# A change to a kernel

A Trainium2 kernel in Tile for eight cores. Each change is traced through the code before it is run; then its result is given, and at the end why.

## The inputs

From the reference program:

~~~python
D_MODEL = 1024
BATCH = 1
SEQ = 256
DEPTH = 1
N_ATTN_HEADS = 8
ATTN_HEAD_DIM = 64
ATTN_WIDTH = N_ATTN_HEADS * ATTN_HEAD_DIM
MOBA_BLOCK = 256
MOBA_TOPK = 3
Q_BLOCK = 128
GMLP_GROUPS = 8
GMLP_GROUP_DIM = 64
GMLP_WIDTH = GMLP_GROUPS * GMLP_GROUP_DIM
GMLP_CHUNK = 128
IN_SPLITS = (ATTN_WIDTH, 2 * ATTN_WIDTH, 3 * ATTN_WIDTH,
             3 * ATTN_WIDTH + GMLP_WIDTH, 3 * ATTN_WIDTH + 2 * GMLP_WIDTH,
             3 * ATTN_WIDTH + 2 * GMLP_WIDTH + D_MODEL)
IN_COLS = 3 * ATTN_WIDTH + 2 * GMLP_WIDTH + 2 * D_MODEL
PEER_HEADS = 8
PEER_N_KEYS = 128
PEER_N_EXPERTS = PEER_N_KEYS * PEER_N_KEYS
PEER_QUERY_DIM = 256
PEER_HALF = PEER_QUERY_DIM // 2
PEER_TOPK = 16
PEER_TOKEN_BLOCK = 128
ALPHA = float((2.0 * DEPTH) ** 0.25)
BETA = float((8.0 * DEPTH) ** -0.25)
LN_EPS = 1e-5
kernel_name = 'moba_gmlp_peer_deepnorm_adaln_block'
_drawn_inputs = setup_float32
def setup_float32(seed: int = 0) -> dict:
    key = jax.random.key(0)
    ks = jax.random.split(key, 24)
    L, D = DEPTH, D_MODEL
    nrm = lambda k, shape, s: jax.random.normal(k, shape, jnp.float32) * s
    return {
        'x': nrm(ks[0], (BATCH, SEQ, D), 1.0),
        'c': nrm(ks[1], (BATCH, D), 1.0),
        'w_cond': nrm(ks[2], (L, D, 6 * D), 0.2 * D ** -0.5),
        'b_cond': nrm(ks[3], (L, 6 * D), 0.01),
        'w_in': nrm(ks[4], (L, D, IN_COLS), D ** -0.5),
        'w_attn_up': nrm(ks[5], (L, ATTN_WIDTH, D), ATTN_WIDTH ** -0.5),
        'w_gmlp_up': nrm(ks[6], (L, GMLP_WIDTH, D), GMLP_WIDTH ** -0.5),
        'w_out': nrm(ks[7], (L, D, D), BETA * D ** -0.5),
        'sgu_ln_g': 1.0 + nrm(ks[8], (L, GMLP_GROUPS, GMLP_GROUP_DIM), 0.02),
        'sgu_ln_b': nrm(ks[9], (L, GMLP_GROUPS, GMLP_GROUP_DIM), 0.02),
        'w_spatial': nrm(ks[10], (L, GMLP_GROUPS, GMLP_CHUNK, GMLP_CHUNK), 0.5 * GMLP_CHUNK ** -0.5),
        'b_spatial': 1.0 + nrm(ks[11], (L, GMLP_GROUPS, GMLP_CHUNK), 0.02),
        'ln1_g': 1.0 + nrm(ks[12], (L, D), 0.02),
        'ln1_b': nrm(ks[13], (L, D), 0.02),
        'w_peer_q': nrm(ks[14], (L, D, PEER_HEADS * PEER_QUERY_DIM), D ** -0.5),
        'peer_sub_keys': nrm(ks[15], (L, PEER_HEADS, 2, PEER_N_KEYS, PEER_HALF), PEER_HALF ** -0.5),
        'peer_u': nrm(ks[16], (L, PEER_N_EXPERTS, D), D ** -0.5),
        'peer_v': nrm(ks[17], (L, PEER_N_EXPERTS, D), BETA),
        'ln2_g': 1.0 + nrm(ks[18], (L, D), 0.02),
        'ln2_b': nrm(ks[19], (L, D), 0.02),
    }
def setup_float32(seed=0):
    import zlib
    import numpy as np
    out = dict(_drawn_inputs(seed))
    spreads = {}
    factors = {'sgu_ln_g': 15.884,
     'sgu_ln_b': 17.181,
     'b_spatial': 3.417,
     'ln2_g': 24.55,
     'ln2_b': 23.992}
    for name, (base, spread) in spreads.items():
        noise = np.random.default_rng([zlib.crc32(name.encode()), seed]).standard_normal(out[name].shape)
        drawn = base * np.exp(spread * noise) if base else spread * noise
        out[name] = __import__('jax').numpy.asarray(drawn.astype(out[name].dtype))
    for name, factor in factors.items():
        out[name] = (out[name] * factor).astype(out[name].dtype)
    return out
def setup_inputs():
    return {k: jnp.asarray(v).astype(jnp.bfloat16) for k, v in setup_float32(0).items()}
~~~

## The kernel

This version passes the check below.

~~~python
import ml_dtypes
import numpy as np
from concourse import mybir, bass
AX = ("core_a", "core_b", "hbm")
RG = [list(range(8))]
BF = mybir.dt.bfloat16
H = mybir.dt.float16
F32 = mybir.dt.float32
I32 = mybir.dt.int32
ALU = mybir.AluOpType
ACT = mybir.ActivationFunctionType
X_AXIS = mybir.AxisListType.X
ALPHA = float(2.0 ** 0.25)
EPS = 1e-5
NC = 60
def input_shard_spec():
    return {
        "c": (None, AX),
        "w_cond": (None, AX, None),
        "w_attn_up": (None, None, AX),
        "w_gmlp_up": (None, None, AX),
        "sgu_ln_g": (None, AX, None),
        "sgu_ln_b": (None, AX, None),
        "w_spatial": (None, AX, None, None),
        "b_spatial": (None, AX, None),
        "w_out": (None, AX, None),
        "w_peer_q": (None, None, AX),
        "peer_sub_keys": (None, AX, None, None, None),
        "peer_u": (None, AX, None),
        "peer_v": (None, AX, None),
    }
def _bias():
    q = np.arange(128)
    bias = np.full((8, 128, 384), -1e30, np.float32)
    for h in range(8):
        sl = 2.0 ** -(h + 1)
        for tile, off, nk in ((0, 0, 128), (1, 128, 256)):
            t = q[:, None] + 128 * tile
            k = np.arange(nk)[None, :]
            bias[h, :, off:off + nk] = np.where(t >= k, -sl * (t - k), -1e30)
    return bias.astype(ml_dtypes.bfloat16)
def _codes():
    code = [b for b in range(16)]
    code += [a * 16 + b for a in (1, 2, 3) for b in range(8)]
    code += [a * 16 + b for a in (4, 5, 6, 7) for b in range(3)]
    code += [a * 16 for a in range(8, 16)]
    assert len(code) == NC
    need = {a * 16 + b for a in range(16) for b in range(16) if (a + 1) * (b + 1) <= 16}
    assert need <= set(code)
    return code
def _consts():
    p = np.arange(128)
    ident = np.eye(128, dtype=np.float32)
    selm = (np.arange(136)[None, :] == 7 + 8 * (p[:, None] % 16)).astype(np.float32)
    qm = np.where(p[:, None] // 8 == p[None, :] // 8, 1.0 / 1024, 0.0).astype(np.float32)
    cd = np.broadcast_to(np.array(_codes(), dtype=np.float32), (128, NC))
    f = np.concatenate([selm, qm, cd], axis=1).astype(ml_dtypes.bfloat16)
    return ident.astype(ml_dtypes.bfloat16), f
def kernel(tc, ins, outs):
    nc = tc.nc
    V, S, G, T, Y = nc.vector, nc.scalar, nc.gpsimd, nc.tensor, nc.sync
    out = outs[0]
    id_np, cf_np = _consts()
    bias_t = nc.inline_tensor(_bias(), name="alibi_bias")
    id_t = nc.inline_tensor(id_np, name="const_id")
    cf_t = nc.inline_tensor(cf_np, name="const_f")
    SYNC = mybir.DependencyInfo(mybir.DependencyClass.Sync, mybir.DependencyReason.DATA)
    def after(inst, other):
        tc.add_manual_dep(inst.ins, other.ins.name, SYNC, reason="issue order of bulk loads")
        return inst
    from contextlib import ExitStack
    with ExitStack() as es:
        P1 = es.enter_context(tc.sbuf_pool(name="persist", bufs=1))
        UR = es.enter_context(tc.sbuf_pool(name="uraw", bufs=7))
        OH = es.enter_context(tc.sbuf_pool(name="oh", bufs=2))
        PSA = es.enter_context(tc.psum_pool(name="psa", bufs=2))
        PSW = es.enter_context(tc.psum_pool(name="psw", bufs=1))
        PSU = es.enter_context(tc.psum_pool(name="psu", bufs=2))
        PSB = es.enter_context(tc.psum_pool(name="psb", bufs=3))
        def sb(name, shape, dt, tag=None):
            return P1.tile(shape, dt, name=name, tag=tag or name)
        def ps(name, shape, dt=F32):
            return PSA.tile(shape, dt, name=name, tag="psa")
        def psu(name, shape, dt=F32):
            return PSU.tile(shape, dt, name=name, tag="psu")
        def psb(name, shape, dt=F32):
            return PSB.tile(shape, dt, name=name, tag="psb")
        modp1 = sb("modp1", [128, 16], F32)
        modp2 = [sb(f"modp2{j}", [128, (8, 24)[j]], F32) for j in range(2)]
        modr1 = sb("modr1", [128, 8, 16], F32)
        modr2 = [sb(f"modr2{j}", [128, 8, (8, 24)[j]], F32) for j in range(2)]
        cat = sb("cat", [128, 256], H)
        catr = sb("catr", [128, 8, 256], H)
        mrg = sb("mrg", [128, 256], H)
        h2 = sb("h2", [128, 8, 32], H)
        h2r = sb("h2r", [128, 8, 8, 32], H)
        info = [sb(f"info{h}", [48, 128], H) for h in range(2)]
        infor = [sb(f"infor{h}", [128, 3, 16], H) for h in range(2)]
        gs = [sb("gs0", [128, 8, 16, 16], H)]
        gr = [sb(f"gr{h}", [128, 8, 16, 16], H) for h in range(2)]
        pp = [sb(f"pp{h}", [128, 1024], H) for h in range(2)]
        pr0 = gr[0][:].rearrange("p s a b -> p (s a b)")[:, 0:1024].rearrange("p (s d) -> p s d", s=8)
        pr1 = [sb(f"pr1{i}", [128, n], H) for i, n in enumerate((512, 384, 128))]
        fin = [sb(f"fin{h}", [128, 128], BF) for h in range(2)]
        finr = [sb(f"finr{h}", [64, 8, 256], BF) for h in range(2)]
        shared = [modr1, catr, h2r] + modr2 + infor + gr + pr1 + finr
        cT = sb("cT", [128, 1], BF)
        S.dma_start(out=cT[:], in_=ins["c"][0].unsqueeze(1))
        x_sb = sb("x_sb", [128, 2, 1024], BF, "xw0")
        xd = ins["x"][0]
        Y.dma_start(out=x_sb[:, 0, :], in_=xd[0:128, :])
        Y.dma_start(out=x_sb[:, 1, :], in_=xd[128:256, :])
        wc = sb("wc", [128, 6144], BF, "big")
        S.dma_start(out=wc[:, 0:2048], in_=ins["w_cond"][0][:, 0:2048])
        identb = sb("identb", [128, 128], BF)
        Y.dma_start(out=identb[:], in_=id_t[:, :])
        vrow = sb("vrow", [16, 128], BF)
        Y.dma_start(out=vrow[:], in_=ins["b_cond"][0][0:2048].rearrange("(a p) -> a p", p=128))
        pid = Y.partition_id()
        wsrc = sb("wsrc", [128, 512], H)
        V.memset(wsrc[:], 0.0)
        onesb = sb("onesb", [1, 64], BF)
        G.memset(onesb[:], 1.0)
        negh = sb("negh", [128, 2], F32)
        G.memset(negh[:], -0.5)
        epst = sb("epst", [128, 1], F32)
        G.memset(epst[:], EPS)
        onesm = sb("onesm", [128, 128], BF)
        G.memset(onesm[:], 1.0 / 1024)
        ones1 = sb("ones1", [128, 128], BF)
        G.memset(ones1[:], 1.0)
        scr = sb("scr", [128, 1], F32)
        def rsqrt(o, v, n):
            V.tensor_scalar(o, v, EPS, None, op0=ALU.add)
            G.tensor_tensor(o, o, negh[:, 0:n], op=ALU.pow)
        cc = es.enter_context(tc.collective(replica_groups=RG, shared_outs=[t[:] for t in shared], sems=24))
        sem = cc.sems
        nx = [0]
        def xchg(dst, src, **kw):
            k = nx[0]
            nx[0] += 1
            inc = cc.remote_dma_broadcast_einops(dst, src, remote_sem=sem[k], **kw)
            cc.wait_inc(sem[k], inc, acquire=[dst])
        es.enter_context(tc.manual_schedule(engines={mybir.EngineType.PE, mybir.EngineType.DVE, mybir.EngineType.Activation, mybir.EngineType.Pool, mybir.EngineType.SP}))
        S.activation(scr[:], epst[:], ACT.Gelu)
        cth = sb("cth", [128, 1], F32)
        S.activation(cth[:], cT[:], ACT.Tanh, scale=0.5)
        cs = sb("cs", [128, 1], H)
        pwm = PSW.tile([128, 512], F32, name="pwm")
        def warm(n):
            for _ in range(n):
                T.matmul(pwm[:], wsrc[:, 0:128], wsrc[:], start=True, stop=True)
        for _ in range(5):
            T.matmul(pwm[:], wsrc[:, 0:128], x_sb[:, 1, 0:512], start=True, stop=True)
        vt_ps = psu("vt_ps", [128, 16], BF)
        T.transpose(vt_ps[:], vrow[:], identb[0:16, 0:16])
        vt8 = sb("vt8", [128, 48], F32)
        vg = sb("vg", [128, 16], F32)
        win = ins["w_in"][0].rearrange("(k p) c -> p k c", p=128)
        wqk = sb("wqk", [128, 8, 128], BF, "wqkd")
        wgu = sb("wgu", [128, 8, 64], BF)
        wvg = sb("wvg", [128, 8, 128], BF, "wvg_sE")
        wga = sb("wga", [128, 8, 128], BF, "wga_gt2r")
        wgg = sb("wgg", [128, 8, 128], BF, "wgg_x1z")
        Y.dma_start(out=wvg[:, :, 0:64], in_=win[:, :, bass.ds(pid * 64 + 1024, 64)])
        Y.dma_start(out=wvg[:, :, 64:128], in_=win[:, :, bass.ds(pid * 64 + 2048, 64)])
        xn = sb("xn", [128, 2, 1024], H, "xw1")
        st = sb("st", [128, 2, 2, 6], F32)
        mv = sb("mv", [128, 2, 2], F32)
        rs = sb("rs", [128, 2], F32)
        def xstats(i):
            for j in range(2):
                V.bn_stats(st[:, i, j, :], x_sb[:, i, 512 * j:512 * j + 512])
        def xaggr(i):
            V.bn_aggr(mv[:, i, :], st[:, i].rearrange("p a b -> p (a b)"))
            rsqrt(rs[:, i:i + 1], mv[:, i, 1:2], 1)
        def xnorm(i):
            V.tensor_scalar(xn[:, i, :], x_sb[:, i, :], mv[:, i, 0:1], rs[:, i:i + 1], op0=ALU.subtract, op1=ALU.mult)
        identh = sb("identh", [128, 128], H)
        xstats(0)
        nb = sb("nb", [128, 1], F32)
        V.scalar_tensor_tensor(cs[:], cth[:], 1.0, cT[:], op0=ALU.add, op1=ALU.mult)
        xaggr(0)
        G.tensor_scalar(nb[:], mv[:, 0, 0:1], rs[:, 0:1], -1.0, op0=ALU.mult, op1=ALU.mult)
        S.activation(xn[:, 0, :], x_sb[:, 0, :], ACT.Identity, scale=rs[:, 0:1], bias=nb[:])
        xstats(1)
        V.bn_aggr(mv[:, 1, :], st[:, 1].rearrange("p a b -> p (a b)"))
        V.tensor_scalar(vt8[:, 0:16], vt_ps[:], 0.125, None, op0=ALU.mult)
        rsqrt(rs[:, 1:2], mv[:, 1, 1:2], 1)
        V.tensor_scalar(vt8[:, 8:16], vt8[:, 8:16], 0.125, None, op0=ALU.add)
        pm1 = psu("pm1", [128, 16])
        for j in range(16):
            pm1_mm = T.matmul(pm1[:, j:j + 1], wc[:, 128 * j:128 * j + 128], cs[:], start=True, stop=True)
        warm(1)
        mp1 = V.scalar_tensor_tensor(modp1[:], pm1[:], 0.5, vt8[:, 0:16], op0=ALU.mult, op1=ALU.add)
        xchg(modr1[:], modp1[:], repeat="R p f -> S p R f")
        V.tensor_copy(identh[:], identb[:])
        xnorm(1)
        Y.dma_start(out=wqk[:, :, 0:64], in_=win[:, :, bass.ds(pid * 64, 64)])
        after(Y.dma_start(out=wqk[:, :, 64:128], in_=win[:, :, bass.ds(pid * 64 + 512, 64)]), mp1)
        wsp = sb("wsp", [128, 128], BF)
        Y.dma_start(out=wsp[:], in_=ins["w_spatial"][0, 0])
        bias = sb("bias", [128, 384], BF)
        Y.dma_start(out=bias[:], in_=bias_t[bass.ds(pid, 1), :, :].rearrange("a p f -> p (a f)"))
        bsp = sb("bsp", [1, 128], BF)
        sgb = sb("sgb", [128, 2, 64], BF)
        Y.dma_start(out=bsp[:], in_=ins["b_spatial"][0])
        Y.dma_start(out=wgu[:], in_=win[:, :, bass.ds(pid * 64 + 1536, 64)])
        Y.dma_start(out=wga[:], in_=win[:, :, bass.ds(pid * 128 + 2560, 128)])
        Y.dma_start(out=sgb[:, 0, :], in_=ins["sgu_ln_g"][0].broadcast_to([128, 64]))
        Y.dma_start(out=sgb[:, 1, :], in_=ins["sgu_ln_b"][0].broadcast_to([128, 64]))
        Y.dma_start(out=wgg[:], in_=win[:, :, bass.ds(pid * 128 + 3584, 128)])
        def load_wc(j):
            return Y.dma_start(out=wc[:, 2048 + 1024 * j:3072 + 1024 * j], in_=ins["w_cond"][0][:, 2048 + 1024 * j:3072 + 1024 * j])
        load_wc(0)
        wup = sb("wup", [128, 8, 128], BF, "wup_s2")
        Y.dma_start(out=wup[0:64], in_=ins["w_attn_up"][0].rearrange("(r p) c -> p r c", p=64))
        Y.dma_start(out=wup[64:128], in_=ins["w_gmlp_up"][0].rearrange("(r p) c -> p r c", p=64))
        xo = sb("xo", [32, 1024], BF)
        Y.dma_start(out=xo[:], in_=xd[bass.ds(pid * 32, 32), :])
        vraw = sb("vraw", [128, 6, 8], BF)
        Y.dma_start(out=vraw[:, 0:4, :], in_=ins["b_cond"][0][2048:6144].rearrange("(m p k) -> p m k", m=4, k=8))
        Y.dma_start(out=vraw[:, 4, :], in_=ins["ln1_g"][0].rearrange("(p k) -> p k", k=8))
        Y.dma_start(out=vraw[:, 5, :], in_=ins["ln1_b"][0].rearrange("(p k) -> p k", k=8))
        xb = [psb("xt0", [128, 2, 256], H), psb("xt1", [128, 2, 256], H), psu("xt2", [128, 2, 256], H), psu("xt3", [128, 1, 256], H), psb("xt4", [128, 1, 256], H)]
        xt = [xb[k // 2][:, k % 2] for k in range(6)] + [xb[3][:, 0], xb[4][:, 0]]
        for i in range(2):
            for k in range(8):
                T.transpose(xt[k][:, 128 * i:128 * i + 128], xn[:, i, 128 * k:128 * k + 128], identh[:])
        wspm = sb("wspm", [128, 128], BF)
        G.affine_select(wspm[:], wsp[:], pattern=[[-1, 128]], compare_op=ALU.is_ge, fill=0.0, base=0, channel_multiplier=1)
        ms1 = sb("ms1", [128, 16], F32)
        V.tensor_reduce(ms1[:], modr1[:].rearrange("p r c -> p c r"), axis=X_AXIS, op=ALU.add)
        hT = sb("hT", [128, 8, 256], H, "hTgs")
        for k in range(8):
            if k in (0, 1, 4, 5, 6):
                V.tensor_scalar(hT[:, k, :], xt[k], ms1[:, 8 + k:9 + k], ms1[:, k:k + 1], op0=ALU.mult, op1=ALU.add)
            else:
                S.activation(hT[:, k, :], xt[k], ACT.Identity, bias=ms1[:, k:k + 1], scale=ms1[:, 8 + k:9 + k])
        pvg = ps("pvg", [128, 2, 128])
        pqk = ps("pqk", [128, 256])
        KO = (0, 2, 1, 3, 4, 5, 6, 7)
        for n, k in enumerate(KO):
            for i in range(2):
                T.matmul(pvg[:, i, :], hT[:, k, 128 * i:128 * i + 128], wvg[:, k, :], start=(n == 0 and i == 0), stop=(n == 7), skip_group_check=True)
        for n, k in enumerate(KO):
            T.matmul(pqk[:], wqk[:, k, :], hT[:, k, :], start=(n == 0), stop=(n == 7))
        def zmm(po, w, ks=range(8)):
            for k in ks:
                T.matmul(po, w[:, k, :], hT[:, k, :], start=(k == 0), stop=(k == 7))
        pS = [psb(f"pS{i}", [128, 256]) for i in range(2)]
        QT = ((0, 128), (128, 256))
        for i, (o, n) in enumerate(QT):
            T.matmul(pS[i][:, 0:n], identb[:], bias[:, o:o + n], start=True, stop=False)
        pwt = psu("pwt", [128, 128], BF)
        T.transpose(pwt[:], wspm[:], identb[:])
        pgu = psu("pgu", [128, 256])
        zmm(pgu[64:128, :], wgu, range(3))
        gv = sb("gv", [128, 2, 64], F32)
        S.activation(gv[:], pvg[:, :, 64:128], ACT.Gelu)
        S.activation(scr[:], epst[:], ACT.Exp)
        st2 = sb("st2", [128, 2, 6], F32)
        mv2 = sb("mv2", [128, 2, 2], F32)
        rs2 = sb("rs2", [128, 2], F32)
        vv = sb("vv", [128, 2, 64], H)
        vvb = sb("vvb", [128, 2, 64], H)
        for i in range(2):
            V.bn_stats(st2[:, i, :], gv[:, i, :])
        qT = sb("qT", [64, 256], H)
        kT = sb("kT", [64, 256], H)
        vsb = sb("vsb", [128, 2, 64], H)
        wspT = sb("wspT", [128, 128], BF)
        V.tensor_scalar(qT[:], pqk[0:64, :], 0.125, None, op0=ALU.mult)
        V.tensor_copy(kT[:], pqk[64:128, :])
        V.tensor_copy(vsb[:], pvg[:, :, 0:64])
        V.tensor_copy(wspT[:], pwt[:])
        for i in range(2):
            V.bn_aggr(mv2[:, i, :], st2[:, i, :])
        rsqrt(rs2[:], mv2[:, :, 1], 2)
        for i, (o, n) in enumerate(QT):
            T.matmul(pS[i][:, 0:n], qT[:, 128 * i:128 * i + 128], kT[:, 0:n], start=False, stop=True)
        zmm(pgu[64:128, :], wgu, range(3, 8))
        pr_ = sb("pr_", [128, 384], F32)
        prb = sb("prb", [128, 384], H)
        mx = sb("mx", [128, 2], F32)
        sm = sb("sm", [128, 2], F32)
        ptp = [psb(f"ptp{i}", [128, n // 128, 128], H) for i, (o, n) in enumerate(QT)]
        ptb = sb("ptb", [128, 3, 128], H)
        for i, (o, n) in enumerate(QT):
            V.tensor_reduce(mx[:, i:i + 1], pS[i][:, 0:n], axis=X_AXIS, op=ALU.max, negate=True)
            S.activation(pr_[:, o:o + n], pS[i][:, 0:n], ACT.Exp, bias=mx[:, i:i + 1], accum_out=sm[:, i:i + 1])
        S.activation(scr[:], epst[:], ACT.Gelu)
        guT = sb("guT", [128, 256], F32)
        S.activation(guT[64:128, :], pgu[64:128, :], ACT.Gelu)
        def soft(i):
            o, n = QT[i]
            V.reciprocal(sm[:, i:i + 1], sm[:, i:i + 1])
            V.tensor_scalar(prb[:, o:o + n], pr_[:, o:o + n], sm[:, i:i + 1], None, op0=ALU.mult)
            for b in range(n // 128):
                j = o // 128 + b
                T.transpose(ptp[i][:, b, :], prb[:, 128 * j:128 * j + 128], identh[:])
        sg = sb("sg", [128, 2, 256], H)
        pgate = ps("pgate", [128, 256])
        def vvn(i):
            V.tensor_scalar(vv[:, i, :], gv[:, i, :], mv2[:, i, 0:1], rs2[:, i:i + 1], op0=ALU.subtract, op1=ALU.mult)
        psv = psu("psv", [128, 256])
        for i in range(2):
            T.matmul(psv[64:128, 128 * i:128 * i + 128], onesb[:], bsp[:], start=(i == 0), stop=False, skip_group_check=True)
        zmm(pgate[:], wga, range(3))
        soft(0)
        vvn(0)
        vvn(1)
        zmm(pgate[:], wga, range(3, 8))
        soft(1)
        pgate2 = psb("pgate2", [128, 256])
        V.tensor_tensor(vv[:], vv[:], sgb[:, 0:1, :].broadcast_to([128, 2, 64]), op=ALU.mult)
        V.tensor_copy(ptb[:, 0:1], ptp[0][:])
        V.tensor_tensor(vvb[:], vv[:], sgb[:, 1:2, :].broadcast_to([128, 2, 64]), op=ALU.add)
        V.tensor_copy(ptb[:, 1:3], ptp[1][:])
        for i in range(2):
            T.matmul(psv[64:128, 128 * i:128 * i + 128], vvb[:, i, :], wspT[:], start=False, stop=(i == 1), skip_group_check=True)
        pat = ps("pat", [64, 256])
        T.matmul(pat[:, 0:128], vsb[:, 0, :], ptb[:, 0, :], start=True, stop=True)
        T.matmul(pat[:, 128:256], vsb[:, 0, :], ptb[:, 1, :], start=True, stop=False)
        T.matmul(pat[:, 128:256], vsb[:, 1, :], ptb[:, 2, :], start=False, stop=True)
        V.tensor_tensor(cat[64:128, :], psv[64:128, :], guT[64:128, :], op=ALU.mult)
        xchg(catr[64:128], cat[64:128, :], repeat="R p f -> S p R f")
        cat_s = S.copy(cat[0:64, :], pat[:])
        xchg(catr[0:64], cat[0:64, :], repeat="R p f -> S p R f")
        wout = sb("wout", [128, 1024], BF, "wv")
        after(Y.dma_start(out=wout[:], in_=ins["w_out"][0]), cat_s)
        urs = {}
        VT = ((0,), (5,), (6,), (7,), (11,), (12, 13), (14, 15))
        vset = sum(VT, ())
        u_gate = [None]
        def u_dma(**kw):
            r = Y.dma_start(**kw)
            if u_gate[0] is not None:
                after(r, u_gate[0])
            return r
        def u_load(il):
            g0 = [g for g in VT if il in g]
            n = len(g0[0]) if g0 else 1
            t = UR.tile([128, 1024], BF, name="ur", tag="ur") if n == 1 else sb("ur2", [128, 1024 * n], BF, {12: "xw1", 14: "xw0"}[il])
            if not g0:
                urs[il] = t[:]
                return Y.dma_start(out=t[:], in_=ins["peer_u"][0][128 * il:128 * il + 128, :])
            for i in range(n):
                urs[il + i] = t[:, 1024 * i:1024 * i + 1024]
            for a in range(4):
                r = u_dma(out=t[32 * a:32 * a + 32].rearrange("p (g d) -> p g d", d=256),
                                in_=ins["peer_u"][0][128 * il:128 * il + 128 * n, 256 * a:256 * a + 256].rearrange("(g j) d -> j g d", j=32))
            return r
        def u_vt(il):
            V.transpose(uT[:, il].rearrange("p k e -> p (k e)").bitcast(F32).rearrange("p (b g j) -> p b g j", b=4, g=4),
                        urs[il].bitcast(F32).rearrange("p (g i b) -> p b g i", g=4, b=4))
        def u_st(il, k):
            if il not in vset:
                return uT[:, il, k, :]
            return uT[:, il].rearrange("p k e -> p (k e)").rearrange("p (b e two) -> p b e two", b=4, two=2)[:, k // 2, :, k % 2]
        vm = vt8[:, 16:48]
        G.tensor_scalar(vm, vraw[:, 0:4, :].rearrange("p m k -> p (m k)"), 0.125, None, op0=ALU.mult)
        for lo in (0, 16):
            G.tensor_scalar(vm[:, lo:lo + (16 if lo else 8)], vm[:, lo:lo + (16 if lo else 8)], 0.125, None, op0=ALU.add)
        G.tensor_copy(vg[:], vraw[:, 4:6, :].rearrange("p m k -> p (m k)"))
        zmm(pgate2[:], wgg)
        S.activation(sg[:, 0, :], pgate[:], ACT.Tanh, scale=0.5)
        S.activation(sg[:, 1, :], pgate2[:], ACT.Tanh, scale=0.5)
        mods = sb("mods", [128, 32], F32)
        def mod_send(g):
            lo, hi = ((0, 8), (8, 32))[g]
            pm2 = (psb if g else ps)("pm2", [128, hi - lo])
            for j in range(lo, hi):
                T.matmul(pm2[:, j - lo:j - lo + 1], wc[:, 1024 * (2 + j // 8) + j % 8:1024 * (3 + j // 8):8], cs[:], start=True, stop=True)
            r = V.scalar_tensor_tensor(modp2[g][:], pm2[:], 0.5, vt8[:, 16 + lo:16 + hi], op0=ALU.mult, op1=ALU.add)
            xchg(modr2[g][:], modp2[g][:], repeat="R p f -> S p R f")
            return r
        def mod_recv(g):
            lo, hi = ((0, 8), (8, 32))[g]
            V.tensor_reduce(mods[:, lo:hi], modr2[g][:].rearrange("p r c -> p c r"), axis=X_AXIS, op=ALU.add)
        after(load_wc(1), mod_send(0))
        load_wc(2)
        load_wc(3)
        u_load(0)
        def mat(nm, col):
            m = sb(nm, [128, 8, 32], H)
            G.tensor_copy(m[:], col.unsqueeze(2).broadcast_to([128, 8, 32]))
            return m
        g1m = mat("g1m", vg[:, 0:8])
        b1m = mat("b1m", vg[:, 8:16])
        x1z = sb("x1z", [128, 8, 2, 16, 4], H, "wgg_x1z")
        G.memset(x1z[:], 0.0)
        id32 = sb("id32", [128, 64], H)
        G.tensor_tensor(id32[:], identh[:, 0:64], identh[:, 64:128], op=ALU.add)
        G.tensor_tensor(id32[:, 0:32], id32[:, 0:32], id32[:, 32:64], op=ALU.add)
        nmask = sb("nmask", [128, 2, 128], I32)
        G.iota(nmask[:], pattern=[[0, 2], [1, 128]], base=0, channel_multiplier=0)
        aidx = sb("aidx", [128, 16, 16], H)
        G.iota(aidx[:], pattern=[[1, 16], [0, 16]], base=0, channel_multiplier=0, allow_small_or_imprecise_dtypes=True)
        iotax = sb("iotax", [128, 128, 8], H)
        G.iota(iotax[:], pattern=[[1, 128], [0, 8]], base=0, channel_multiplier=0, allow_small_or_imprecise_dtypes=True)
        pxo = psu("pxo", [128, 8, 32], BF)
        for k in range(8):
            T.transpose(pxo[:, k, :], xo[:, k::8], identb[0:32, 0:32])
        xoT = sb("xoT", [128, 8, 32], H)
        S.activation(xoT[:], pxo[:], ACT.Copy, scale=ALPHA)
        S.preload_act_table_set("natural_log_exp_and_others")
        pG = psb("pG", [128, 256])
        pA = psb("pA", [128, 256])
        for r in range(8):
            T.matmul(pG[:], wup[64:128, r, :], catr[64:128, r, :], start=(r == 0), stop=(r == 7))
        for r in range(8):
            T.matmul(pA[:], wup[0:64, r, :], catr[0:64, r, :], start=(r == 0), stop=(r == 7))
        warm(2)
        m1 = sb("m1", [128, 256], H)
        m2 = sb("m2", [128, 256], H)
        V.scalar_tensor_tensor(m2[:], sg[:, 1, :], 1.0, pG[:], op0=ALU.add, op1=ALU.mult)
        V.scalar_tensor_tensor(m1[:], sg[:, 0, :], 1.0, pA[:], op0=ALU.add, op1=ALU.mult)
        V.tensor_tensor(mrg[:], m1[:], m2[:], op=ALU.add)
        mod_recv(0)
        gt1h = sb("gt1h", [128, 8], F32)
        V.tensor_scalar(gt1h[:], mods[:, 0:8], 0.5, None, op0=ALU.mult)
        po = gs[0][:].rearrange("p s a b -> p s (a b)").rearrange("p s (k t) -> p s k t", k=8)
        por = gr[1][:].rearrange("p s a b -> p s (a b)").rearrange("p s (k t) -> p s k t", k=8)
        for q in range(4):
            pop = (psb if q % 2 == 0 else ps)("pop", [128, 2, 256])
            for j in range(2):
                T.matmul(pop[:, j, :], wout[:, 2 * q + j::8], mrg[:], start=True, stop=True)
            for j in range(2):
                k = 2 * q + j
                o, i = po[:, :, k, :], pop[:, j, :].rearrange("p (s t) -> p s t", s=8)
                if q % 2 == 0:
                    V.tensor_scalar(o, i, gt1h[:, k:k + 1], None, op0=ALU.mult)
                else:
                    S.activation(o, i, ACT.Copy, scale=gt1h[:, k:k + 1])
            if q % 2:
                xchg(por[:, :, 2 * q - 2:2 * q + 2, :], po[:, :, 2 * q - 2:2 * q + 2, :], rearrange="R p S k t -> S p R k t")
        mp_op = mod_send(1)
        after(u_load(1), mp_op)
        u_load(2)
        u_load(3)
        u_load(4)
        wq = sb("wq", [128, 8, 256], BF)
        uT = sb("uT", [128, 16, 8, 128], BF)
        pts = {}
        def u_tr(il):
            pts[il] = psu("upt", [128, 8, 128], BF)
            for k in range(8):
                T.transpose(pts[il][:, k, :], urs[il][:, k::8], identb[:])
        def u_ev(il, E):
            if E == "V":
                V.tensor_copy(uT[:, il], pts[il][:])
            else:
                S.copy(uT[:, il], pts[il][:])
        u_vt(0)
        warm(1)
        pO = [psb(f"pO{g}", [128, 4, 32]) for g in range(2)]
        for g in range(2):
            T.matmul(pO[g][:], identh[:], xoT[:, 4 * g:4 * g + 4, :], start=True, stop=False)
            for r in range(8):
                T.matmul(pO[g][:], identh[:], por[:, r, 4 * g:4 * g + 4, :], start=False, stop=(r == 7))
        def bc(v, n=8):
            return v.unsqueeze(2).broadcast_to([128, n, 32])
        def bcm(v):
            return v.unsqueeze(1).broadcast_to([128, 8, 32])
        def ln_T(nm, y, o, g, b, parts, after_mm):
            sq = sb(nm + "_sq", [128, 8, 32], BF)
            pst = ps(nm + "_st", [128, 32])
            pse = ps(nm + "_se", [128, 32])
            for lo, hi in parts(sq):
                for k in range(lo, hi):
                    T.matmul(pst[:], onesm[:], y[:, k, :], start=(k == 0), stop=(k == 7))
                for k in range(lo, hi):
                    T.matmul(pse[:], onesm[:], sq[:, k, :], start=(k == 0), stop=(k == 7))
            after_mm()
            mu2 = sb(nm + "_mu2", [128, 32], F32)
            muh = sb(nm + "_muh", [128, 32], H)
            va = sb(nm + "_va", [128, 32], F32)
            rd = sb(nm + "_rd", [128, 32], H)
            t = sb(nm + "_t", [128, 8, 32], H)
            hv = (slice(0, 4), slice(4, 8))
            S.activation(mu2[:], pst[:], ACT.Square)
            V.tensor_tensor(va[:], pse[:], mu2[:], op=ALU.subtract)
            S.activation(va[:], va[:], ACT.Ln, bias=epst[:])
            S.activation(rd[:], va[:], ACT.Exp, scale=-0.5)
            V.tensor_copy(muh[:], pst[:])
            for s_ in hv:
                V.tensor_tensor(t[:, s_], y[:, s_], bcm(muh[:])[:, s_], op=ALU.subtract)
            for s_ in hv:
                V.tensor_tensor(t[:, s_], t[:, s_], g[:, s_], op=ALU.mult)
            for s_ in hv:
                V.tensor_tensor(t[:, s_], t[:, s_], bcm(rd[:])[:, s_], op=ALU.mult)
            return [V.tensor_tensor(o[:, s_], t[:, s_], b[:, s_], op=ALU.add) for s_ in hv]
        yy = sb("yy", [128, 8, 32], H)
        def y1_parts(sq):
            for g in range(2):
                sl = slice(4 * g, 4 * g + 4)
                (S.copy if g else V.tensor_copy)(yy[:, sl], pO[g][:])
                S.activation(sq[:, sl], pO[g][:], ACT.Square)
                yield 4 * g, 4 * g + 4
        def y2_parts(sq):
            for g in range(2):
                sl = slice(4 * g, 4 * g + 4)
                V.tensor_tensor(sq[:, sl], yy[:, sl], yy[:, sl], op=ALU.mult)
                yield 4 * g, 4 * g + 4
        def mid1():
            u_tr(1)
            u_tr(2)
            warm(1)
        sc2m, sh2m = sb("sc2m", [128, 8, 32], H), sb("sh2m", [128, 8, 32], H)
        gt2c = sb("gt2c", [128, 8], H)
        ln_T("l1", yy[:], yy[:], g1m[:], b1m[:], y1_parts, mid1)
        Y.dma_start(out=wq[:], in_=ins["w_peer_q"][0].rearrange("(p k) c -> p k c", k=8))
        keys = sb("keys", [128, 2, 128], BF)
        Y.dma_start(out=keys[:], in_=ins["peer_sub_keys"][0, 0].rearrange("c n h -> n c h"))
        u_load(5)
        u_ev(1, "S")
        gt2r = sb("gt2r", [128, 2, 512], H, "wga_gt2r")
        def mid2():
            mod_recv(1)
            G.tensor_copy(gt2c[:], mods[:, 24:32])
            G.tensor_copy(sc2m[:], mods[:, 16:24].unsqueeze(2).broadcast_to([128, 8, 32]))
            G.tensor_copy(sh2m[:], mods[:, 8:16].unsqueeze(2).broadcast_to([128, 8, 32]))
            for c in range(4):
                G.tensor_copy(x1z[32 * c:32 * c + 32, :, :, :, c], yy[32 * c:32 * c + 32].rearrange("p k (h t) -> p k h t", h=2))
            u_tr(3)
            for d in range(2):
                for k in range(8):
                    T.matmul(pgt[d][:, k::8], gt2c[:, k:k + 1].broadcast_to([128, 128]), identh[:, 64 * d:64 * d + 64], start=True, stop=True)
        pgt = [psb(f"pgt{d}", [128, 512]) for d in range(2)]
        h2_op = ln_T("l2", yy[:], h2[:], sc2m[:], sh2m[:], y2_parts, mid2)
        for g in range(2):
            xchg(h2r[:, :, 4 * g:4 * g + 4, :], h2[:, 4 * g:4 * g + 4, :], repeat="R p k t -> S p R k t")
        u_ev(2, "S")
        u_ev(3, "S")
        u_tr(4)
        u_ev(4, "S")
        S.activation(scr[:], epst[:], ACT.Gelu)
        pkt = ps("pkt", [128, 2, 128], BF)
        for c in range(2):
            T.transpose(pkt[:, c, :], keys[:, c, :], identb[:])
        warm(4)
        kyT = sb("kyT", [128, 2, 128], BF)
        V.tensor_copy(kyT[:], pkt[:])
        u_vt(5)
        u_gate[0] = h2_op[1]
        u_load(6)
        u_gate[0] = None
        u_load(7)
        cf = sb("cf", [128, 264 + NC], BF)
        Y.dma_start(out=cf[:], in_=cf_t[:, :])
        for il in (8, 9, 10, 11, 12):
            u_load(il)
        g2b2 = sb("g2b2", [128, 2, 128], BF)
        for j, nm in enumerate(("ln2_g", "ln2_b")):
            Y.dma_start(out=g2b2[:, j, :], in_=ins[nm][0].rearrange("(c d) -> c d", c=8).unsqueeze(0).broadcast_to([16, 8, 128]))
        u_load(14)
        vw = sb("vw", [128, 16, 1024], BF, "wv")
        vq = [(d, q) for d in range(2) for q in range(4)]
        def v_load(n, gate=None):
            for _ in range(n):
                d, q = vq.pop(0)
                x = Y.dma_start(out=vw[:, 4 * q:4 * q + 4, 512 * d:512 * d + 512],
                                in_=ins["peer_v"][0][512 * q:512 * q + 512, 512 * d:512 * d + 512].rearrange("(a p) d -> p a d", p=128))
                if gate is not None:
                    after(x, gate)
                    gate = None
        v_load(2)
        cdi = sb("cdi", [128, 2, NC], I32)
        G.tensor_copy(cdi[:], cf[:, 264:264 + NC].unsqueeze(1).broadcast_to([128, 2, NC]))
        selm = cf[:, 0:136]
        qm = sb("qm", [128, 128], F32)
        G.tensor_copy(qm[:], cf[:, 136:264])
        h2v = h2r[:].rearrange("p r k (h t) -> p k h r t", h=2)
        pqT = sb("pqT", [128, 2, 256], H)
        ga = sb("ga", [128, 16, 256], H, "big")
        def aT(il, mid=None):
            pa = psb("pa", [128, 256])
            for k in range(8):
                if k == 4 and mid:
                    mid()
                T.matmul(pa[:], u_st(il, k), h2v[:, k], start=(k == 0), stop=(k == 7))
            S.activation(ga[:, il, :], pa[:], ACT.Gelu)
        pq = [ps(f"pq{c}", [128, 256]) for c in range(2)]
        for ks, c in ((range(4), 0), (range(4), 1), (range(4, 8), 0), (range(4, 8), 1)):
                for k in ks:
                    T.matmul(pq[c][:], wq[:, k, 128 * c:128 * c + 128], h2v[:, k], start=(k == 0), stop=(k == 7))
        S.copy(pqT[:, 0, :], pq[0][:])
        S.copy(pqT[:, 1, :], pq[1][:])
        u_vt(6)
        for d in range(2):
            S.copy(gt2r[:, d, :], pgt[d][:])
        sE = sb("sE", [128, 2, 2, 128], F32, "wvg_sE")
        s2 = sb("s2", [128, 2, 2, 128], F32, "wup_s2")
        top = sb("top", [128, 2, 2, 16], F32)
        def scores():
            for i in range(2):
                pss = ps("pss", [128, 2, 128])
                for c in range(2):
                    T.matmul(pss[:, c, :], pqT[:, c, 128 * i:128 * i + 128], kyT[:, c, :], start=True, stop=True)
                if i == 0:
                    u_vt(7)
                V.scalar_tensor_tensor(sE[:, i].rearrange("p a b -> p (a b)").bitcast(I32), pss[:].rearrange("p a b -> p (a b)").bitcast(I32),
                                       -128, nmask[:].rearrange("p a b -> p (a b)"), op0=ALU.bitwise_and, op1=ALU.bitwise_or)
        def ut(il):
            u_tr(il)
            u_ev(il, "S")
        aT(0, scores)
        pxr = psu("pxr", [128, 256])
        for k in range(8):
            T.matmul(pxr[:, k::8], x1z[:, k].rearrange("p h t c -> p (h t c)"), id32[:, 0:32], start=True, stop=True)
        x1row = sb("x1row", [128, 256], H)
        x1w = S.activation(x1row[:], pxr[:], ACT.Copy, scale=ALPHA)
        x1r = [sb(f"x1r{h}", [128, 128], H) for h in range(2)]
        for h in range(2):
            Y.dma_start(out=x1r[h][:], in_=x1row[64 * h:64 * h + 64, :].rearrange("q (e d) -> q e d", e=2))
        aT(1)
        aT(2)
        aT(3)
        def onehot(h, t8, mid=None):
            oa = OH.tile([128, 128, 8], H, name="oa", tag="oa")
            ob = OH.tile([128, 128, 8], H, name="ob", tag="ob")
            def col(x):
                return infor[h][:, x, 8 * t8:8 * t8 + 8].unsqueeze(1).broadcast_to([128, 128, 8])
            V.tensor_tensor(oa[:], iotax[:], col(0), op=ALU.is_equal)
            if mid:
                mid()
            V.tensor_tensor(ob[:], iotax[:], col(1), op=ALU.is_equal)
            if t8 == 0:
                G.tensor_tensor(oa[:], oa[:], col(2), op=ALU.mult)
            else:
                V.tensor_tensor(oa[:], oa[:], col(2), op=ALU.mult)
            return oa, ob
        IC = [(i, c) for i in range(2) for c in range(2)]
        for i, c in IC:
            V.max(top[:, i, c, 0:8], sE[:, i, c, :])
        for i, c in IC:
            V.match_replace(s2[:, i, c, :], top[:, i, c, 0:8], sE[:, i, c, :], -3e38)
        for i, c in IC:
            V.max(top[:, i, c, 8:16], s2[:, i, c, :])
        idi = sb("idi", [128, 2, 2, 16], I32)
        V.tensor_scalar(idi[:], top[:].bitcast(I32), 127, None, op0=ALU.bitwise_and)
        idx = [sb(f"idx{i}", [128, 2, 16, 16], H) for i in range(2)]
        for i in range(2):
            G.tensor_copy(idx[i][:], idi[:, i].unsqueeze(3).broadcast_to([128, 2, 16, 16]))
        cand = sb("cand", [128, 2, NC], F32)
        def pair(o, a0, na, nb):
            V.tensor_tensor(cand[:, :, o:o + na * nb].rearrange("p i (a b) -> p i a b", a=na),
                            top[:, :, 0, a0:a0 + na].unsqueeze(3).broadcast_to([128, 2, na, nb]),
                            top[:, :, 1, 0:nb].unsqueeze(2).broadcast_to([128, 2, na, nb]), op=ALU.add)
        pair(0, 0, 1, 16)
        pair(16, 1, 3, 8)
        pair(40, 4, 4, 3)
        pair(52, 8, 8, 1)
        candf = cand[:].rearrange("p a b -> p (a b)").bitcast(I32)
        V.scalar_tensor_tensor(candf, candf, -256, cdi[:].rearrange("p a b -> p (a b)"), op0=ALU.bitwise_and, op1=ALU.bitwise_or)
        best = sb("best", [128, 2, 16], F32)
        c2 = sb("c2", [128, 2, NC], F32)
        for i in range(2):
            V.max(best[:, i, 0:8], cand[:, i, :])
        for i in range(2):
            V.match_replace(c2[:, i], best[:, i, 0:8], cand[:, i, :], -3e38)
        for i in range(2):
            V.max(best[:, i, 8:16], c2[:, i])
        dx = sb("dx", [128, 2, 16], F32)
        ge = sb("ge", [128, 2, 16], F32)
        zs = sb("zs", [128, 2], F32)
        V.tensor_tensor(dx[:], best[:], best[:, :, 0:1].broadcast_to([128, 2, 16]), op=ALU.subtract)
        S.activation(dx[:], dx[:], ACT.Tanh, scale=-0.5)
        abi = sb("abi", [128, 2, 2, 16], I32)
        V.tensor_scalar(abi[:, :, 1], best[:].bitcast(I32), 15, None, op0=ALU.bitwise_and)
        V.tensor_scalar(abi[:, :, 0], best[:].bitcast(I32), 4, 15, op0=ALU.logical_shift_right, op1=ALU.bitwise_and)
        abb = sb("abb", [128, 2, 2, 16], H)
        V.tensor_copy(abb[:], abi[:])
        inft = sb("inft", [128, 2, 3, 16], H)
        eq = [sb(f"eq{i}", [128, 2, 16, 16], H) for i in range(2)]
        def lookup(i):
            V.tensor_tensor(eq[i][:], abb[:, i].unsqueeze(2).broadcast_to([128, 2, 16, 16]), aidx[:].unsqueeze(1).broadcast_to([128, 2, 16, 16]), op=ALU.is_equal)
            yield
            V.tensor_tensor(eq[i][:], eq[i][:], idx[i][:], op=ALU.mult)
            yield
            V.tensor_tensor(eq[i][:, :, 0:8], eq[i][:, :, 0:8], eq[i][:, :, 8:16], op=ALU.add)
            yield
            V.tensor_tensor(eq[i][:, :, 0:4], eq[i][:, :, 0:4], eq[i][:, :, 4:8], op=ALU.add)
            yield
            V.tensor_tensor(eq[i][:, :, 0:2], eq[i][:, :, 0:2], eq[i][:, :, 2:4], op=ALU.add)
            yield
            V.tensor_tensor(inft[:, i, 0:2], eq[i][:, :, 0], eq[i][:, :, 1], op=ALU.add)
        def weights():
            V.tensor_scalar(ge[:], dx[:], 1.0, None, op0=ALU.add)
            yield
            V.reciprocal(ge[:], ge[:])
            yield
            V.tensor_scalar(ge[:], ge[:], 2.0, -1.0, op0=ALU.mult, op1=ALU.add)
            yield
            V.tensor_reduce(zs[:], ge[:], axis=X_AXIS, op=ALU.add)
            yield
            V.reciprocal(zs[:], zs[:])
            yield
            V.tensor_tensor(inft[:, :, 2, :], ge[:], zs[:].unsqueeze(2).broadcast_to([128, 2, 16]), op=ALU.mult)
        def weave(*gens):
            gens = list(gens)
            while gens:
                for g in list(gens):
                    try:
                        next(g)
                    except StopIteration:
                        gens.remove(g)
        def send_info(i):
            pin = ps("pin", [48, 128], H)
            T.transpose(pin[:], inft[:, i].rearrange("p a b -> p (a b)"), identh[:])
            r = V.tensor_copy(info[i][:], pin[:])
            xchg(infor[i][:], info[i][:], rearrange="R (x k) (S t) -> S (R k) x t", sizes={"x": 3, "k": 16})
            return r
        ut(8)
        aT(4)
        aT(5)
        ut(9)
        ut(10)
        aT(6)
        weave(lookup(0), weights())
        u_vt(11)
        info_op = [send_info(0)]
        v_load(1, info_op[0])
        weave(lookup(1))
        aT(7)
        aT(8)
        o0 = [onehot(0, 0, lambda: info_op.append(send_info(1)))]
        v_load(2, info_op[1])
        aT(9)
        aT(10)
        aT(11)
        gs_op = [None]
        def gmat(h, t8, o, ev="SS"):
            oa, ob = o
            for b in range(2):
                pg = (psu if b else ps)("pg", [128, 4, 128])
                for q in range(4):
                    T.matmul(pg[:, q, :], ob[:, :, 4 * b + q], oa[:, :, 4 * b + q], start=True, stop=True)
                t0 = 8 * t8 + 4 * b
                gs_op[0] = (S.copy if ev[b] == "S" else V.tensor_copy)(gs[h][:, :, :, t0:t0 + 4].rearrange("p s i t -> p (s i) t"), pg[:].rearrange("p t i -> p i t"))
        gav = ga[:].rearrange("p i (h r t) -> p i h r t", h=2, r=8)
        W = [sb(f"W{h}", [128, 16, 8, 16], H, f"xw{h}") for h in range(2)]
        def wmul(h, i4s=range(4)):
            for i4 in i4s:
                V.tensor_tensor(W[h][:, 4 * i4:4 * i4 + 4], gav[:, 4 * i4:4 * i4 + 4, h], gr[h][:, :, 4 * i4:4 * i4 + 4, :].rearrange("p r i t -> p i r t"), op=ALU.mult)
        gs.append(sb("gs1", [128, 8, 16, 16], H, "hTgs"))
        o0.append(onehot(0, 1))
        u_vt(12)
        u_vt(13)
        gmat(0, 1, o0[1])
        gmat(0, 0, o0[0], "VS")
        xchg(gr[0][:], gs[0][:], rearrange="R p S i t -> S p R i t")
        v_load(3, gs_op[0])
        u_vt(14)
        u_vt(15)
        for il in range(12, 15):
            aT(il)
        o1 = [onehot(1, 0)]
        wmul(0, range(3))
        aT(15)
        wmul(0, [3])
        o1.append(onehot(1, 1))
        S.preload_act_table_set("natural_log_exp_and_others")
        def v_mm(h, lo, n, mid=None, at=12):
            pv = psb("pv", [128, n])
            for il in range(16):
                if mid and il == at:
                    mid()
                T.matmul(pv[:], W[h][:, il].rearrange("p r t -> p (r t)"), vw[:, il, lo:lo + n], start=(il == 0), stop=(il == 15))
            return pv
        def v_out(h, lo, n, pv, dst=None):
            V.tensor_tensor(pp[h][:, lo:lo + n], pv[:], gt2r[:].rearrange("p d o -> p (d o)")[:, lo:lo + n], op=ALU.mult)
            if dst is not None:
                xchg(dst[:], pp[h][:, lo:lo + n], rearrange="R (S t) d -> S (R t) d")
        epsr = sb("epsr", [1, 130], F32)
        G.memset(epsr[:], EPS)
        G.memset(epsr[:, 128:129], 0.0)
        G.memset(epsr[:, 129:130], 1.0)
        ov = out[0].flatten().rearrange("(r h q d) -> h q r d", r=8, h=2, q=64)
        class Finish:
            def __init__(self, h):
                self.h = h
                self.mv = sb(f"mv3{h}", [128, 2], F32)
                if h == 0:
                    y = sb("y0", [128, 128], F32)
                    V.tensor_reduce(y[:], pr0.rearrange("q r d -> q d r"), axis=X_AXIS, op=ALU.add)
                    V.tensor_tensor(y[:], y[:], x1r[0][:], op=ALU.add)
                    self.tiles = [y, y]
                    return
                self.tiles = [psu("pf", [128, 128]), psb("pf2", [128, 128])]
                for o in self.tiles:
                    T.matmul(o[:], identh[:], x1r[1][:], start=True, stop=False)
            def sel(self, c, src):
                for o in self.tiles:
                    T.matmul(o[:], selm[:, 7 - c:135 - c], src, start=False, stop=(c == 7))
            def stats(self):
                h = self.h
                junk = sb(f"junk{h}", [128, 128], BF)
                S.activation(junk[:], self.tiles[1][:], ACT.Square, accum_out=self.mv[:, 1:2])
                V.tensor_reduce(self.mv[:, 0:1], self.tiles[0][:], axis=X_AXIS, op=ALU.add)
            def mm(self):
                self.pms = ps("pms", [128, 2])
                T.matmul(self.pms[:], epsr[:, 0:128], epsr[:, 128:130], start=True, stop=False)
                T.matmul(self.pms[:], qm[:], self.mv[:], start=False, stop=True)
            def end(self):
                h, pf, pms = self.h, self.tiles[0], self.pms
                msq = sb(f"msq{h}", [128, 1], F32)
                nv = sb(f"nv{h}", [128, 1], F32)
                mt = sb(f"mt{h}", [128, 2], F32)
                V.tensor_copy(mt[:], pms[:])
                S.activation(msq[:], mt[:, 0:1], ACT.Square)
                S.activation(nv[:], msq[:], ACT.Ln, bias=mt[:, 1:2], scale=-1.0)
                S.activation(nv[:], nv[:], ACT.Exp, scale=-0.5)
                yn = sb(f"yn{h}", [128, 128], F32)
                V.scalar_tensor_tensor(yn[:], pf[:], mt[:, 0:1], g2b2[:, 0, :], op0=ALU.subtract, op1=ALU.mult)
                V.scalar_tensor_tensor(fin[h][:], yn[:], nv[:], g2b2[:, 1, :], op0=ALU.mult, op1=ALU.add)
                for q in self.parts():
                    xchg(finr[h][q].rearrange("q r (e d) -> q r e d", e=2), fin[h][2 * q.start:2 * q.stop], repeat="R (q e) d -> S q R e d", sizes={"e": 2})
            def parts(self):
                return [slice(0, 32), slice(32, 64)] if self.h else [slice(0, 64)]
            def store(self):
                h = self.h
                for q, E in zip(self.parts(), (Y, S)):
                    E.dma_start(out=ov[h][q], in_=finr[h][q])
        def gmat1():
            gmat(1, 0, o1[0])
            gmat(1, 1, o1[1])
            xchg(gr[1][:], gs[1][:], rearrange="R p S i t -> S p R i t")
        v_out(0, 0, 512, v_mm(0, 0, 512, gmat1))
        wmul(1)
        v_out(0, 512, 512, v_mm(0, 512, 512))
        xchg(pr0[:], pp[0][:], rearrange="R (S t) (c d) -> S (t c) R d", sizes={"c": 8})
        f0 = Finish(0)
        f0.stats()
        v_out(1, 0, 512, v_mm(1, 0, 512), pr1[0])
        p = v_mm(1, 512, 384, f0.mm, 8)
        f0.end()
        v_out(1, 512, 384, p, pr1[1])
        p = v_mm(1, 896, 128)
        f1 = Finish(1)
        for c in range(4):
            f1.sel(c, pr1[0][:, 128 * c:128 * c + 128])
        for c in range(3):
            f1.sel(4 + c, pr1[1][:, 128 * c:128 * c + 128])
        v_out(1, 896, 128, p, pr1[2])
        f0.store()
        f1.sel(7, pr1[2][:])
        f1.stats()
        f1.mm()
        f1.end()
        f1.store()
~~~

## The check

Each version is built for the chip and then run in the instruction-level simulator with its race detector on. The run must end, and the outputs must be finite and agree with the reference within bounds. A version can fail by a data race, a semaphore race, a deadlock, NaN or inf, wrong values, a read of memory that it has not written, or a refusal by the build. The simulator fills memory that was never written with NaN and refuses most reads of bytes that still belong to an earlier tile. Tile gives a tile its slot at its first write; tiles of one tag take their slots in the order in which the code first writes them, while other ready work may be reordered; a deadlock over slots is found when the kernel is built. The race detector takes semaphore waits and drains, with what follows from them, as order. Queue order serves between TensorE's matmuls and transposes, except in the row-tile case below; on another engine it does not order a compute instruction's write after an earlier compute instruction's read, whatever the distance. It also counts as data races, when nothing orders them, two engines on one PSUM bank and 32-partition quadrant, reads included; two matmuls from different row tiles of one tiling mode into one bank and quadrant; and two Pool instructions in which different Q7 cores both read or both write the same 16 partitions, the cores being counted from each operand's start partition. A wait on an engine's compute instruction covers its earlier compute instructions. Most reads of SBUF or PSUM bytes last written under another tensor's name are refused, padding included.

## Change 1, to the kernel above

~~~diff
--- before.py
+++ after.py
@@ -539,7 +539,7 @@
         pkt = ps("pkt", [128, 2, 128], BF)
         for c in range(2):
             T.transpose(pkt[:, c, :], keys[:, c, :], identb[:])
-        warm(4)
+        warm(1)
         kyT = sb("kyT", [128, 2, 128], BF)
         V.tensor_copy(kyT[:], pkt[:])
         u_vt(5)
@@ -598,8 +598,6 @@
                 pss = ps("pss", [128, 2, 128])
                 for c in range(2):
                     T.matmul(pss[:, c, :], pqT[:, c, 128 * i:128 * i + 128], kyT[:, c, :], start=True, stop=True)
-                if i == 0:
-                    u_vt(7)
                 V.scalar_tensor_tensor(sE[:, i].rearrange("p a b -> p (a b)").bitcast(I32), pss[:].rearrange("p a b -> p (a b)").bitcast(I32),
                                        -128, nmask[:].rearrange("p a b -> p (a b)"), op0=ALU.bitwise_and, op1=ALU.bitwise_or)
         def ut(il):
@@ -719,13 +717,14 @@
         ut(10)
         aT(6)
         weave(lookup(0), weights())
-        u_vt(11)
+        u_vt(7)
         info_op = [send_info(0)]
         v_load(1, info_op[0])
         weave(lookup(1))
         aT(7)
         aT(8)
         o0 = [onehot(0, 0, lambda: info_op.append(send_info(1)))]
+        u_vt(11)
         v_load(2, info_op[1])
         aT(9)
         aT(10)
~~~

### Trace

1. Hunks in order.
 - `warm(4)` becomes `warm(1)` after the `pkt` transposes: three fewer matmuls into `pwm` (pool psw, one bank).
 - `u_vt(7)` leaves `scores()`, i == 0: a VectorE read of the `ur` tile for il 7 and a write of `uT[:, 7]`.
 - After `weave(lookup(0), weights())`, `u_vt(11)` is replaced by `u_vt(7)`.
 - `u_vt(11)` goes after `onehot(0, 0, ...)` and before `v_load(2, info_op[1])`.
 - No shape, tag, semaphore index or exchange call is edited.

2. `warm`: `T.matmul(pwm[:], wsrc[:, 0:128], wsrc[:], start=True, stop=True)`. Nothing reads `pwm`, and psw holds only that tile. Does anything wait on one of the removed matmuls? The next consumer is `V.tensor_copy(kyT[:], pkt[:])`, whose producers are the two transposes into `pkt`, in pool psa. Its wait belongs to those transposes. The removed matmuls carry no data and no wait goes with them. Closed: only PE time changes.

3. Does `uT[:, 7]` get written before it is read? The only reader is `aT(7)` through `u_st(7, k)`, eight matmuls. New order: `aT(6)`, weave, `u_vt(7)`, `send_info(0)`, `weave(lookup(1))`, `aT(7)`. The write precedes the read in code, so the tracked read-after-write gives PE a wait on it. The view is the same de-interleaved one because 7 stays in `vset`. Closed by `u_vt(7)` standing above `aT(7)`.

4. Does `uT[:, 11]` get the same? New order: `o0 = [onehot(0, 0, ...)]`, `u_vt(11)`, `v_load(2, ...)`, `aT(9)`, `aT(10)`, `aT(11)`. The write is still first. Source `urs[11]` was loaded by the `u_load` loop over (8, 9, 10, 11, 12), much earlier. Closed.

5. Do later reads hold up slots of `ur` (7 buffers)? Single tiles in first-write order: il 0 to 6 take seven slots. Then 7 follows 0, 8 follows 1, 9 follows 2, 10 follows 3, 11 follows 4. That is 12 tiles, so the last one takes the slot of il 4. No tile follows 5, 6, 7 or 11. il 12 and 14 use tags xw1 and xw0. Hence nothing waits for the release of the il 7 or il 11 tile, and the moved reads block no load. The waits on Y are for `u_vt(0)` and `u_tr(1)` to `u_tr(4)`, all unmoved.

6. Can the in-order engines now form a cycle?
 - VectorE: lookup(0)/weights, `u_vt(7)`, copy of `pin` 0, lookup(1), first `oa` compare, copy of `pin` 1, `ob` compare, `u_vt(11)`, onehot(0, 1).
 - TensorE: `aT(6)`, pin 0, `aT(7)`, `aT(8)`, pin 1, `aT(9)`, `aT(10)`, `aT(11)`.
 The critical place is pin 1: VectorE waits there for TensorE, which must first finish `aT(7)`. `aT(7)` needs `u_vt(7)`, earlier on VectorE, so it is already satisfiable. `aT(8)` needs `ut(8)`, evacuated by ScalarE. `aT(11)` needs `u_vt(11)`, after the pin 1 copy, and pin 1 precedes `aT(11)` on TensorE. Had `u_vt(7)` also been moved behind onehot, this would close a cycle; it was not.
 - Y: `v_load(2, info_op[1])` waits for the pin 1 copy; il 7 and 11 loads are issued before that. No cycle.

7. In `scores()`, does the removed instruction leave a dependency bare? `u_vt(7)` touched only `ur` and `uT`; the STT reads `pss`, `nmask` and writes `sE`. Its wait is on the `pss` matmuls. The second `pss` takes the other psa slot as before. Nothing else leaned on it.

8. New neighbours: `u_vt(11)` may run beside the GpSimd `G.tensor_tensor(oa[:], oa[:], col(2), op=ALU.mult)`. The Trainium skill says the two engines may contend for a shared SBUF port pair, which blocks one of them; that is time, and the operands are disjoint. ScalarE evacuations in `ut(8)` to `ut(10)` write `uT[:, 8]` to `uT[:, 10]`, disjoint from slices 7 and 11. The transpose uses no PSUM bank.

9. Cross-core order: `xchg` call order is unchanged (info 0, info 1, then gr[0]), so indices `nx` match. Reuse of `gr[0]` as `pr0` rests on `wmul(0)` preceding `onehot(1, 1)` on VectorE, and that feeds the gr[1] exchange; both are untouched.

10. Weighing: no fault found. The riskiest new access is the `aT(7)` read of `uT[:, 7]` with VectorE blocked later at pin 1; it is closed by `u_vt(7)` placed before `info_op = [send_info(0)]`. The forecast is a pass, with different timing only.

Verdict before the run: it passes the check (chance of passing: 95 in 100).

### Result

The version passed the check.

## Why change 1 passed

A near version read memory that it had not written, or went out of bounds:

~~~text
concourse.bass_interp.WorkerFailure: Worker process crashed during simulation: 1 (exit code 1), 2 (exit code 1), 3 (exit code 1), 4 (exit code 1), 5 (exit code 1), 6 (exit code 1), 7 (exit code 1), 8 (exit code 1)
Worker 1 raised RuntimeError: Attempt to read data for sbuf tensor uT_567 (id: 106) accessed memory that's uninitialized
(The other workers' errors are in this exception's `raised`, and on stderr.)
~~~

From that version to this one:

~~~diff
--- before.py
+++ after.py
@@ -725,4 +725,5 @@
         aT(8)
         o0 = [onehot(0, 0, lambda: info_op.append(send_info(1)))]
+        u_vt(11)
         v_load(2, info_op[1])
         aT(9)
@@ -744,5 +745,4 @@
                 V.tensor_tensor(W[h][:, 4 * i4:4 * i4 + 4], gav[:, 4 * i4:4 * i4 + 4, h], gr[h][:, :, 4 * i4:4 * i4 + 4, :].rearrange("p r i t -> p i r t"), op=ALU.mult)
         gs.append(sb("gs1", [128, 8, 16, 16], H, "hTgs"))
-        u_vt(11)
         o0.append(onehot(0, 1))
         u_vt(12)
~~~

The place most easily broken is the new position of `u_vt(11)`, the only writer of `uT[:, 11]`. Its only reader is `aT(11)`, through `u_st(11, k)`. In this version `u_vt(11)` stands after `o0 = [onehot(0, 0, ...)]` and above `aT(9)`, `aT(10)`, `aT(11)`, so the read follows a traced write and PE waits for it.

In the near version `u_vt(11)` stood after `gs.append(sb("gs1", ...))`, below `aT(11)`. The eight matmuls then had no earlier writer to wait for, and the run stopped with "Attempt to read data for sbuf tensor uT_567 ... uninitialized". The message names the tensor and not the slice; it is slice 11, since that line is the only difference and every other slice is written as in the version that passed. The rule comes from the code and the message: Tile orders a read behind writes already traced, and a later write becomes only a write after the read.

The other move holds the same way: `u_vt(7)` stands above `aT(7)`. It also precedes the second `pin` copy on VectorE, so TensorE reaches that transpose without a cycle. The dropped `warm` matmuls write only `pwm`, which nothing reads.

On a chip. No chip run of this version is shown, and a pass in the simulator leaves that open.

The trace in hindsight. The forecast was right. Step 4 decided it, by placing the write of slice 11 above `aT(11)`; step 3 does so for slice 7, and the engine orders listed in step 6 rule out a cycle. Step 5 holds for what it asks, the slots of `ur`: its list of waits on Y covers those slots only, and Y has other waits, such as the explicit gates `u_gate[0] = h2_op[1]` and `info_op[1]`; step 6 treats the latter. One sentence of step 6 is false: "Had `u_vt(7)` also been moved behind onehot, this would close a cycle". Behind `onehot(0, 0, ...)` it would stand below `aT(7)` in the code, so `aT(7)` would have no earlier write to wait for and would read slice 7 unwritten, the fault of the near version and not a deadlock. The result settles the doubt about a cycle through `pin` and that about the moved transposes.

To carry over. When a transpose that fills one slice of a buffer is moved later, check that it still stands above the first matmul that reads that slice, and that in-order engines meeting at a later copy form no cycle.
